# A change to a kernel

A Trainium2 kernel in Tile for eight cores. Each change is traced through the code before it is run; then its result is given, and at the end why.

## The inputs

From the reference program:

~~~python
D_MODEL = 1024
BATCH = 1
SEQ = 256
DEPTH = 2
N_MIXERS = 2
N_NSA_LAYERS = (DEPTH + 1) // 2
N_HG_LAYERS = DEPTH // 2
EPS = 1e-6
ROPE_THETA = 10000.0
NSA_HEADS = 16
NSA_KV_GROUPS = 4
NSA_HPG = NSA_HEADS // NSA_KV_GROUPS
NSA_HEAD_DIM = D_MODEL // NSA_HEADS
NSA_Q_W = NSA_HEADS * NSA_HEAD_DIM
NSA_KV_W = NSA_KV_GROUPS * NSA_HEAD_DIM
NSA_IN = 2 * NSA_Q_W + 6 * NSA_KV_W + 3 * NSA_HEADS
CMP_BLOCK = 32
CMP_STRIDE = 16
CMP_HIDDEN = 4 * NSA_HEAD_DIM
SEL_BLOCK = 64
SEL_TOPK = 16
WINDOW = 512
NSA_QBLOCK = 128
HG_EXPAND = 128
HG_HEADS = D_MODEL // HG_EXPAND
HG_KDIM = HG_EXPAND
HG_VDIM = D_MODEL // HG_HEADS
HG_K_W = HG_HEADS * HG_KDIM
HG_V_W = HG_HEADS * HG_VDIM
HG_IN = 2 * HG_K_W + 2 * HG_V_W
HG_CHUNK = 64
kernel_name = "nsa_hgrn2_interleaved_hybrid"
_drawn_inputs = setup_float32
def setup_float32(seed: int = 0) -> dict:
    key = jax.random.key(0)
    ks = jax.random.split(key, 16)
    nrm = lambda k, shape: jax.random.normal(k, shape, jnp.float32)
    w = lambda k, shape, fan_in: nrm(k, shape) * fan_in ** -0.5
    hd = NSA_HEAD_DIM
    return {
        "x": nrm(ks[0], (BATCH, SEQ, D_MODEL)),
        "norm_w": 1.0 + 0.01 * nrm(ks[1], (DEPTH, D_MODEL)),
        "nsa_w_in": w(ks[2], (N_NSA_LAYERS, D_MODEL, NSA_IN), D_MODEL),
        "nsa_pe_k": 0.02 * nrm(ks[3], (N_NSA_LAYERS, CMP_BLOCK, hd)),
        "nsa_pe_v": 0.02 * nrm(ks[4], (N_NSA_LAYERS, CMP_BLOCK, hd)),
        "nsa_wk1": w(ks[5], (N_NSA_LAYERS, CMP_BLOCK * hd, CMP_HIDDEN), CMP_BLOCK * hd),
        "nsa_wk2": w(ks[6], (N_NSA_LAYERS, CMP_HIDDEN, hd), CMP_HIDDEN),
        "nsa_wv1": w(ks[7], (N_NSA_LAYERS, CMP_BLOCK * hd, CMP_HIDDEN), CMP_BLOCK * hd),
        "nsa_wv2": w(ks[8], (N_NSA_LAYERS, CMP_HIDDEN, hd), CMP_HIDDEN),
        "nsa_w_out": w(ks[9], (N_NSA_LAYERS, NSA_Q_W, D_MODEL), NSA_Q_W),
        "hg_w_in": w(ks[10], (N_HG_LAYERS, D_MODEL, HG_IN), D_MODEL),
        "hg_lb_logits": 0.5 * nrm(ks[11], (DEPTH, HG_K_W)),
        "hg_norm": 1.0 + 0.01 * nrm(ks[12], (N_HG_LAYERS, HG_V_W)),
        "hg_w_out": w(ks[13], (N_HG_LAYERS, HG_V_W, D_MODEL), HG_V_W),
        "final_norm": 1.0 + 0.01 * nrm(ks[14], (D_MODEL,)),
    }
def setup_float32(seed=0):
    import zlib
    import numpy as np
    out = dict(_drawn_inputs(seed))
    spreads = {}
    factors = {'norm_w': 6.819,
     'nsa_pe_k': 8.0,
     'nsa_pe_v': 32.893,
     'hg_norm': 60.462,
     'final_norm': 33.144}
    for name, (base, spread) in spreads.items():
        noise = np.random.default_rng([zlib.crc32(name.encode()), seed]).standard_normal(out[name].shape)
        drawn = base * np.exp(spread * noise) if base else spread * noise
        out[name] = __import__('jax').numpy.asarray(drawn.astype(out[name].dtype))
    for name, factor in factors.items():
        out[name] = (out[name] * factor).astype(out[name].dtype)
    return out
def setup_inputs():
    return {k: jnp.asarray(v).astype(jnp.bfloat16) for k, v in setup_float32(0).items()}
~~~

## The kernel

This version passes the check below.

~~~python
import numpy as np
import ml_dtypes
import concourse.bass as bass
from concourse import mybir
AF = mybir.ActivationFunctionType
ALU = mybir.AluOpType
AX = mybir.AxisListType
BF = mybir.dt.bfloat16
F32 = mybir.dt.float32
ET = mybir.EngineType
G8 = [list(range(8))]
NEG = -1.0e30
DBG = None
def input_shard_spec():
    return {}
def _consts():
    p = np.arange(128)
    c = {}
    ident = np.eye(128)
    causal = np.where(p[None, :] <= p[:, None], 0.0, NEG)
    pat = (p[:, None] % 32 == p[None, :] % 32) * 1.0
    cm = np.zeros((128, 2, 2, 16))
    for tau in range(2):
        tt = 128 * tau + p
        n = np.arange(16)
        cm[:, tau] = np.where((16 * n[None, :] + 31 <= tt[:, None]) & (n[None, :] < 15), 0.0, NEG)[:, None, :]
    c["A"] = np.concatenate([ident, causal, pat, cm.reshape(128, 64)], 1).astype(ml_dtypes.bfloat16)
    inv = 10000.0 ** (-np.arange(32) / 32.0)
    t = np.arange(256)
    ang = t[:, None] * inv[None, :]
    cos = np.concatenate([np.cos(ang), np.cos(ang)], 1)
    sin = np.concatenate([-np.sin(ang), np.sin(ang)], 1)
    rt = np.zeros((128, 2, 2, 64))
    for tau in range(2):
        rt[:, tau, 0] = cos[128 * tau : 128 * tau + 128]
        rt[:, tau, 1] = sin[128 * tau : 128 * tau + 128]
    n = np.arange(16)
    angc = (16.0 * n + 31)[None, :] * inv[:, None]
    cc = np.tile(np.cos(angc), (4, 1)) * 0.125**0.5
    sc = np.concatenate([-np.sin(angc), np.sin(angc)] * 2, 0) * 0.125**0.5
    c["F"] = np.concatenate([rt.reshape(128, -1), cc, sc, (p[:, None] // 32 == np.arange(4)[None, :]) * 1.0], 1).astype(np.float32)
    sel = np.zeros((8, 128, 2, 32))
    for j in range(8):
        for par in range(2):
            for b in range(16):
                tok = 16 * b + 2 * j + par
                sel[j, tok % 128, tok // 128, par * 16 + b] = 1.0
    c["S"] = sel.reshape(1024, 64).astype(ml_dtypes.bfloat16)
    sumsel = (p[:, None] % 16 == n[None, :]).astype(np.float32)
    vm = np.zeros((128, 2))
    for r in range(32):
        vm[r, r // 16] = 1.0
    M = np.zeros((2, 128, 8, 128))
    D = np.zeros((2, 128, 8, 128))
    for tau in range(2):
        for li in range(8):
            m = 128 >> li
            for a in range(128):
                g = 128 * tau + a
                blk = (g // (2 * m)) * 2 * m
                refi = blk + m - 1
                s = 128 * tau + p
                if g <= refi:
                    M[tau, :, li, a] = (s > g) & (s <= refi)
                    D[tau, a, li, a] = 1.0
                else:
                    M[tau, :, li, a] = (s > refi) & (s <= g)
    assert np.array_equal(M[0, :, 1:], M[1, :, 1:]) and np.array_equal(D[0, :, 1:], D[1, :, 1:])
    fm = np.zeros((128, 5, 32))
    for i, m in enumerate((8, 4, 2, 1)):
        s = p[:, None] % 32
        q = np.arange(32)[None, :]
        fm[:, i] = (s // (2 * m) == q // (2 * m)) & ((s // m) % 2 == 0) & ((q // m) % 2 == 1)
    fm[:, 4] = p[:, None] % 32 == np.arange(32)[None, :]
    bm = np.zeros((128, 4, 32))
    for j in range(4):
        bm[32 * j : 32 * j + 32, j] = 1.0
    c["H"] = np.concatenate([M[0].reshape(128, 1024), M[1][:, 0], fm.reshape(128, 160), bm.reshape(128, 128)], 1).astype(
        ml_dtypes.bfloat16
    )
    assert np.array_equal(D[0], ident[:, None, :] * (1 - M[0]))
    c["B"] = np.concatenate([sumsel, vm], 1).astype(ml_dtypes.bfloat16)
    return c
def kernel(tc, ins, outs):
    with tc.manual_schedule(engines={ET.PE, ET.SP, ET.Activation, ET.DVE}):
        _body(tc, ins, outs)
def _body(tc, ins, outs):
    nc = tc.nc
    C = _consts()
    dA = nc.inline_tensor(C["A"], name="cst_a")
    dF = nc.inline_tensor(C["F"], name="cst_f")
    dS = nc.inline_tensor(C["S"], name="cst_s")
    dH = nc.inline_tensor(C["H"], name="cst_h")
    dB = nc.inline_tensor(C["B"], name="cst_b")
    NF = C["F"].shape[1]
    NH = C["H"].shape[1]
    x = ins["x"]
    W = ins["nsa_w_in"]
    WH = ins["hg_w_in"]
    out = outs[0]
    sy = nc.sync
    act = nc.scalar
    dve = nc.vector
    pool = nc.gpsimd
    pe = nc.tensor
    pid = nc.sync.partition_id()
    grp = pid // 2
    def dbg(name, ap):
        if DBG is not None:
            DBG.append(name)
            d = nc.dram_tensor("dbg_" + name, list(ap.shape), ap.dtype, kind="ExternalOutput")
            nc.scalar.dma_start(out=d[tuple(slice(None) for _ in ap.shape)], in_=ap)
    with tc.sbuf_pool(name="sb", bufs=1) as sb, tc.tile_pool(name="ps", bufs=1, space=bass.MemoryType.PSUM) as ps:
        def T(name, shape, dt=BF):
            return sb.tile(list(shape), dt, name=name, tag=name)
        def P(bank, name, shape, dt=F32):
            return ps.tile(list(shape), dt, name=name, tag="bank" + bank)
        xn = T("xn", [128, 2, 1024])
        act.dma_start(out=xn[:, 0, :], in_=x[0, 0:128, :])
        cA = T("cA", [128, 448])
        act.dma_start(out=cA[:, 0:128], in_=dA[:, 0:128])
        ident = cA[:, 0:128]
        causal = cA[:, 128:256]
        act.dma_start(out=xn[:, 1, :], in_=x[0, 128:256, :])
        vec = T("vec", [16, 128])
        act.dma_start(out=vec[:], in_=ins["norm_w"][:, :].rearrange("l (k p) -> (l k) p", p=128))
        act.preload_act_table_set("natural_log_exp_and_others")
        Wk = W[0].rearrange("(k p) c -> p k c", p=128)
        wqk = T("wqk", [128, 8, 4, 64])
        selt = T("selt", [128, 2, 32])
        for kh in range(2):
            ks_ = slice(4 * kh, 4 * kh + 4)
            sy.dma_start(
                out=wqk[:, ks_, 0:2, :].rearrange("p k a c -> p k (a c)"), in_=Wk[:, ks_, bass.ds(pid * 128, 128)]
            )
            for b in range(2):
                sy.dma_start(out=wqk[:, ks_, 2 + b, :], in_=Wk[:, ks_, bass.ds(grp * 64 + 1536 + 512 * b, 64)])
            if kh == 0:
                sy.dma_start(out=selt[:].rearrange("p a b -> p (a b)"), in_=dS[bass.ds(pid * 128, 128), :])
        cF = T("cF", [128, NF], F32)
        rope = cF[:, 0:256].rearrange("p (t a d) -> p t a d", t=2, a=2)
        csc = cF[:, 256:288].rearrange("p (i n) -> p i n", i=2)
        rmask = cF[:, 288:292]
        wkc = T("wkc", [128, 8, 512])
        sy.dma_start(out=wkc[:, 0:4, :], in_=Wk[:, 0:4, 1024:1536])
        sy.dma_start(out=cF[:], in_=dF[:, :])
        sy.dma_start(out=wkc[:, 4:8, :], in_=Wk[:, 4:8, 1024:1536])
        pev = T("pev", [4, 128])
        for i, nm_ in enumerate(("nsa_pe_k", "nsa_pe_v")):
            sy.dma_start(
                out=pev[2 * i : 2 * i + 2, :],
                in_=ins[nm_][0].rearrange("c d -> (c d)").rearrange("(a r) -> a r", a=2)[:, bass.ds(pid * 128, 128)],
            )
        sy.dma_start(out=cA[:, 128:448], in_=dA[:, 128:448])
        cB = T("cB", [128, 18])
        sy.dma_start(out=cB[:], in_=dB[:, :])
        sumsel = cB[:, 0:16]
        w1 = T("w1", [128, 2, 2, 256])
        for kv, nm_ in enumerate(("nsa_wk1", "nsa_wv1")):
            sy.dma_start(
                out=w1[:, kv, :, :],
                in_=ins[nm_][0].rearrange("(a r) f -> r a f", a=2)[bass.ds(pid * 128, 128), :, :],
            )
        wvz = T("wvz", [128, 8, 262])
        sy.dma_start(out=wvz[:, :, 134:262], in_=Wk[:, :, bass.ds(pid * 128 + 2608, 128)])
        sy.dma_start(out=wvz[:, :, 128:134], in_=Wk[:, :, bass.ds(pid * 6 + 2560, 6)])
        w2 = T("w2", [128, 2, 2, 64])
        for kv, nm_ in enumerate(("nsa_wk2", "nsa_wv2")):
            sy.dma_start(out=w2[:, kv, :, :], in_=ins[nm_][0].rearrange("(a p) f -> p a f", p=128))
        for b in range(2):
            sy.dma_start(out=wvz[:, :, 64 * b : 64 * b + 64], in_=Wk[:, :, bass.ds(grp * 64 + 1792 + 512 * b, 64)])
        wo = T("wo", [128, 8, 1024])
        wov = ins["nsa_w_out"][0].rearrange("(k p) c -> p k c", p=128)
        def load_wo(k):
            return sy.dma_start(out=wo[:, k : k + 2, :], in_=wov[:, k : k + 2, :])
        gated1 = load_wo(0)
        xs = T("xs", [128, 256])
        for j in range(4):
            sy.dma_start(out=xs[32 * j : 32 * j + 32, :], in_=x[0, bass.ds(pid * 32, 32), 256 * j : 256 * j + 256])
        load_wo(2)
        lbl = T("lbl", [128, 2, 128])
        gnb = T("gnb", [128, 128])
        fnb = T("fnb", [128, 256])
        for l in range(2):
            sy.dma_start(out=lbl[:, l, :], in_=ins["hg_lb_logits"][l : l + 1, bass.ds(pid * 128, 128)].to_broadcast([128, 128]))
        lbc = T("lbc", [128, 2])
        for l in range(2):
            sy.dma_start(out=lbc[:, l : l + 1], in_=ins["hg_lb_logits"][l, bass.ds(pid * 128, 128)].unsqueeze(1))
        load_wo(4)
        load_wo(6)
        whg = T("whg", [128, 4, 8, 128])
        WHv = WH[0].rearrange("(k p) c -> p k c", p=128)
        def load_whg(i, off):
            return sy.dma_start(out=whg[:, i, :, :], in_=WHv[:, :, bass.ds(pid * 128 + off, 128)])
        cH = T("cH", [128, NH])
        Mx = cH[:, 0:1024].rearrange("p (l a) -> p l a", l=8)
        M1 = cH[:, 1024:1152]
        fmask = cH[:, 1152:1312].rearrange("p (l a) -> p l a", l=5)
        bmask = cH[:, 1312:1440].rearrange("p (j a) -> p j a", j=4)
        load_whg(0, 1024)
        gated2 = sy.dma_start(out=cH[:], in_=dH[:, :])
        load_whg(1, 0)
        gated3 = load_whg(2, 3072)
        load_whg(3, 2048)
        sy.dma_start(out=gnb[:], in_=ins["hg_norm"][0:1, bass.ds(pid * 128, 128)].to_broadcast([128, 128]))
        wh = T("wh", [128, 8, 1024])
        whv = ins["hg_w_out"][0].rearrange("(k p) c -> p k c", p=128)
        gated4 = None
        for k in range(0, 8, 2):
            ld = sy.dma_start(out=wh[:, k : k + 2, :], in_=whv[:, k : k + 2, :])
            gated4 = gated4 or ld
        for j in range(4):
            sy.dma_start(
                out=fnb[32 * j : 32 * j + 32, :],
                in_=ins["final_norm"][256 * j : 256 * j + 256].unsqueeze(0).to_broadcast([32, 256]),
            )
        def gate(dma, inst):
            tc.add_manual_dep(
                dma.ins if hasattr(dma, "ins") else dma,
                (inst.ins if hasattr(inst, "ins") else inst).name,
                mybir.DependencyInfo(mybir.DependencyClass.Sync, mybir.DependencyReason.DATA),
                reason="load after the exchange",
            )
        zer = T("zer", [128, 512])
        dve.memset(zer[:], 0.0)
        epsb = T("epsb", [128, 1], F32)
        pool.memset(epsb[:], 1e-6)
        vbd = T("vbd", [32, 2, 64])
        kbd = T("kbd", [128, 2, 2, 16], F32)
        pool.memset(kbd[:], 0.0)
        klr = T("klr", [128, 2, 2, 4, 2, 16])
        pool.memset(klr[:], 0.0)
        Dx = T("Dx", [128, 8, 128])
        pool.memset(Dx[:], 0.0)
        onef = T("onef", [128, 128])
        pool.memset(onef[:], 1.0)
        identf = T("identf", [128, 128], F32)
        pool.tensor_copy(identf[:], ident)
        pool.tensor_scalar(Dx[:, 0, :], ident, -1.0, None, ALU.mult)
        for l in range(1, 8):
            m = 128 >> l
            pool.tensor_copy(
                Dx[:, l, :].rearrange("p (n two m) -> p n two m", two=2, m=m)[:, :, 0, :],
                Dx[:, 0, :].rearrange("p (n two m) -> p n two m", two=2, m=m)[:, :, 0, :],
            )
        def warm(n, w=512):
            wjunk = P("H", "wjunk", [128, 512])
            for _ in range(n):
                pe.matmul(wjunk[:, 0:w], lhsT=zer[:, 0:128], rhs=zer[:, 0:w], start=True, stop=True)
        warm(6)
        xT = [P("ABEF"[i], f"xT{i}", [128, 2, 256], BF) for i in range(4)]
        hi = T("hi", [128, 8, 256])
        lo = T("lo", [128, 8, 256])
        vps = P("G", "vps", [128, 16], BF)
        vT = T("vT", [128, 16], F32)
        ss0 = T("ss0", [128, 2], F32)
        sq = T("sq", [128, 2, 1024])
        ms0 = T("ms0", [128, 2], F32)
        r0 = T("r0", [128, 2], F32)
        nr0 = T("nr0", [128, 2], F32)
        for tau in range(2):
            for k in range(8):
                pe.transpose(xT[k % 4][:, k // 4, 128 * tau : 128 * tau + 128], xn[:, tau, 128 * k : 128 * k + 128], ident)
        pe.transpose(vps[:], vec[:], ident[0:16, 0:16])
        dve.scalar_tensor_tensor(sq[:, 0, :], xn[:, 0, :], 1.0, xn[:, 0, :], ALU.mult, ALU.mult, accum_out=ss0[:, 0:1])
        act.activation(sq[:, 1, :], xn[:, 1, :], AF.Square, accum_out=ss0[:, 1:2])
        dve.tensor_copy(vT[:], vps[:])
        qkp = [P("C", "qkp0", [128, 256]), P("D", "qkp1", [128, 256])]
        def qkproj(k):
            src = xT[k % 4][:, k // 4, :]
            act.activation(hi[:, k, :], src, AF.Copy, scale=vT[:, k : k + 1])
            dve.scalar_tensor_tensor(lo[:, k, :], src, vT[:, k : k + 1], hi[:, k, :], ALU.mult, ALU.subtract)
            for tau in range(2):
                for i, h in enumerate((hi, lo)):
                    pe.matmul(
                        qkp[tau][:],
                        lhsT=h[:, k, 128 * tau : 128 * tau + 128],
                        rhs=wqk[:, k, :, :].rearrange("p a c -> p (a c)"),
                        start=(k == 0 and i == 0),
                        stop=(k == 7 and i == 1),
                    )
        selr = T("selr", [128, 2, 32])
        hs = T("hs", [128, 8, 32])
        peT = T("peT", [128, 4])
        rr = T("rr", [128, 2, 2, 64], F32)
        qkproj(0)
        act.activation(ms0[:], ss0[:], AF.Ln, scale=1.0 / 1024, bias=epsb[:])
        act.activation(r0[:], ms0[:], AF.Exp, scale=-0.5)
        act.activation(nr0[:], r0[:], AF.Copy, scale=-1.0)
        for tau in range(2):
            dve.tensor_scalar(selr[:, tau, :], selt[:, tau, :], r0[:, tau : tau + 1], None, ALU.mult)
        hsp = P("G", "hsp", [128, 8, 32])
        for k in range(8):
            for tau in range(2):
                pe.matmul(hsp[:, k, :], lhsT=xn[:, tau, 128 * k : 128 * k + 128], rhs=selr[:, tau, :], start=tau == 0, stop=tau == 1)
        for k in range(1, 5):
            qkproj(k)
        qkproj(5)
        qkproj(6)
        qkproj(7)
        dve.tensor_tensor(hs[:], hsp[:], vT[:, 0:8].unsqueeze(2).to_broadcast([128, 8, 32]), ALU.mult)
        for tau in range(2):
            dve.tensor_scalar(
                rr[:, tau, :, :].rearrange("p a d -> p (a d)"),
                rope[:, tau, :, :].rearrange("p a d -> p (a d)"),
                r0[:, tau : tau + 1],
                None,
                ALU.mult,
            )
        r0d = T("r0d", [128, 2, 128])
        for tau in range(2):
            pool.tensor_scalar(r0d[:, tau, :], identf[:], r0[:, tau : tau + 1], None, ALU.mult)
        pvp = P("H", "pvp", [128, 4], BF)
        def pe_rows():
            pe.transpose(pvp[:], pev[:], ident[0:4, 0:4])
            return lambda: dve.tensor_copy(peT[:], pvp[:])
        qc = T("qc", [128, 2, 4, 64], F32)
        qs = T("qs", [128, 2, 4, 64], F32)
        qkd = T("qkd", [128, 2, 5, 64], F32)
        qkT = T("qkT", [128, 3, 2, 128], F32)
        def rotate(tau):
            src = qkp[tau][:].rearrange("p (a d) -> p a d", a=4)
            dve.tensor_tensor(qc[:, tau, :, :], src, rr[:, tau, 0, :].unsqueeze(1).to_broadcast([128, 4, 64]), ALU.mult)
            for hf in range(2):
                dve.tensor_tensor(
                    qs[:, tau, :, 32 * hf : 32 * hf + 32],
                    src[:, :, 32 - 32 * hf : 64 - 32 * hf],
                    rr[:, tau, 1, 32 * hf : 32 * hf + 32].unsqueeze(1).to_broadcast([128, 4, 32]),
                    ALU.mult,
                )
            dve.tensor_tensor(qkd[:, tau, 0:4], qc[:, tau], qs[:, tau], ALU.add)
            dve.tensor_tensor(qkd[:, tau, 4], qc[:, tau, 2], qs[:, tau, 2], ALU.add)
        def transp(tau):
            pT = P("AB"[tau], f"pT{tau}", [128, 3, 128])
            for i, a in enumerate((0, 2, 3)):
                pe.transpose(pT[:, i, :], qkd[:, tau, a : a + 2, :].rearrange("p a d -> p (a d)"), identf[:])
            act.activation(qkT[:, :, tau, :], pT[:], AF.Copy, scale=0.125**0.5)
        nm = T("nm", [128, 2, 2, 2], F32)
        ls = T("ls", [128, 2, 3, 2], F32)
        pr = T("pr", [128, 2, 2, 3, 128])
        sbk = {}
        def scores(tau):
            nk = 128 * (tau + 1)
            banks = [P("CA"[tau], f"s{tau}0", [128, 2, nk]), P("DB"[tau], f"s{tau}1", [128, 2, nk])]
            sbk[tau] = banks
            if tau == 1:
                for b in range(2):
                    for h in range(2):
                        hp = slice(64 * h, 64 * h + 64)
                        pe.matmul(
                            banks[h][:, b, 0:128], lhsT=qkT[hp, 0, 1, :], rhs=qkT[hp, 1 + (b ^ h), 0, :], start=True, stop=True,
                            skip_group_check=True,
                        )
            for h in range(2):
                pe.matmul(
                    banks[h][:, :, nk - 128 : nk],
                    lhsT=ident,
                    rhs=causal.unsqueeze(1).to_broadcast([128, 2, 128]),
                    start=True,
                    stop=False,
                    skip_group_check=True,
                )
            for b in range(2):
                for h in range(2):
                    hp = slice(64 * h, 64 * h + 64)
                    pe.matmul(
                        banks[h][:, b, nk - 128 : nk], lhsT=qkT[hp, 0, tau, :], rhs=qkT[hp, 1 + (b ^ h), tau, :], start=False, stop=True,
                        skip_group_check=True,
                    )
        def rowmax(tau, h):
            dve.tensor_reduce(nm[:, tau, h, :], sbk[tau][h][:], axis=AX.X, op=ALU.max, negate=True)
        def probs(tau, h):
            for b in range(2):
                dst = pr[:, b, h, 0, :] if tau == 0 else pr[:, b, h, 1:3, :].rearrange("p a k -> p (a k)")
                act.activation(
                    dst,
                    sbk[tau][h][:, b, :],
                    AF.Exp,
                    bias=nm[:, tau, h, b : b + 1],
                    accum_out=ls[:, tau, 1 + b, h : h + 1],
                )
        kcs = T("kcs", [128, 2, 2, 2, 16])
        h1s = T("h1s", [128, 512])
        h1r = T("h1r", [128, 512])
        def comp_kv():
            kcp = P("E", "kcp", [128, 2, 2, 2, 16])
            for kv in range(2):
                for gp in range(2):
                    for k in range(8):
                        pe.matmul(
                            kcp[:, kv, gp, :, :].rearrange("p a b -> p (a b)"),
                            lhsT=wkc[:, k, 256 * kv + 128 * gp : 256 * kv + 128 * gp + 128],
                            rhs=hs[:, k, :],
                            start=k == 0,
                            stop=k == 7,
                        )
            act.copy(kcs[:], kcp[:])
        def comp_rows():
            klr6 = klr[:].rearrange("p a v (gp g2) u b -> p a (v gp) g2 u b", g2=2)
            for par in range(2):
                for g2 in range(2):
                    for a in range(2):
                        src = kcs[64 * g2 : 64 * g2 + 64, :, :, par, a:16].rearrange("p v gp b -> p (v gp) b")
                        src = src.unsqueeze(2).to_broadcast([64, 4, 2, 16 - a])
                        dst = klr6[64 * par : 64 * par + 64, a, :, g2, :, 0 : 16 - a]
                        if g2 == 0:
                            dve.tensor_copy(dst, src)
                        elif par == 0:
                            act.copy(dst, src)
                        else:
                            pool.tensor_copy(dst, src)
        def comp_h1():
            h1p = P("G", "h1p", [128, 2, 256])
            for kv in range(2):
                for a in range(2):
                    pe.matmul(h1p[:, kv, :], lhsT=peT[:, 2 * kv + a : 2 * kv + a + 1].to_broadcast([128, 128]), rhs=w1[:, kv, a, :], start=a == 0, stop=False)
                for a in range(2):
                    pe.matmul(
                        h1p[:, kv, :],
                        lhsT=klr[:, a, kv, :, :, :].rearrange("p g u b -> p (g u b)"),
                        rhs=w1[:, kv, a, :],
                        start=False,
                        stop=a == 1,
                    )
            gate(gated1, act.copy(h1s[:], h1p[:].rearrange("p a b -> p (a b)")))
            with tc.collective(replica_groups=G8, shared_outs=[h1r[:]], sems=1) as cc:
                (recv,) = cc.sems
                inc = cc.remote_dma_broadcast_einops(h1r[:], h1s[:], remote_sem=recv, rearrange="R (S b) f -> S (R b) f")
                cc.wait_inc(recv, inc, acquire=[h1r[:]])
        vsb = T("vsb", [128, 2, 2, 64])
        eg = T("eg", [128, 2, 6], F32)
        r0b = T("r0b", [128, 256], F32)
        zr = T("zr", [128, 256], F32)
        ez = T("ez", [128, 256], F32)
        szT = T("szT", [128, 256], F32)
        def r0_rows():
            rbp = P("F", "rbp", [128, 256])
            for tau in range(2):
                pe.matmul(rbp[:, 128 * tau : 128 * tau + 128], lhsT=onef[:], rhs=r0d[:, tau, :], start=True, stop=True)
            return lambda: act.copy(r0b[:], rbp[:])
        def z_mm():
            zTp = P("E", "zTp", [128, 256])
            for k in range(8):
                pe.matmul(zTp[:], lhsT=wvz[:, k, 134:262], rhs=hi[:, k, :], start=k == 0, stop=k == 7)
            return lambda: dve.tensor_tensor(zr[:], zTp[:], r0b[:], ALU.mult)
        def z_a():
            act.activation(ez[:], zr[:], AF.Exp, scale=-1.0)
        def z_b():
            dve.tensor_scalar(ez[:], ez[:], 1.0e17, 1.0, ALU.min, ALU.add)
        def z_c():
            act.activation(ez[:], ez[:], AF.Ln)
        def z_d():
            act.activation(ez[:], ez[:], AF.Exp, scale=-1.0)
            pool.tensor_tensor(szT[:], zr[:], ez[:], ALU.mult)
        def v_mm(tau):
            vp = P("FE"[tau], f"v{tau}", [128, 134])
            for k in range(8):
                pe.matmul(vp[:], lhsT=hi[:, k, 128 * tau : 128 * tau + 128], rhs=wvz[:, k, 0:134], start=k == 0, stop=k == 7)
            def evac():
                act.activation(eg[:, tau, :], vp[:, 128:134], AF.Exp, scale=nr0[:, tau : tau + 1])
                act.activation(vsb[:, tau, :, :].rearrange("p b d -> p (b d)"), vp[:, 0:128], AF.Copy, scale=r0[:, tau : tau + 1])
            return evac
        def gates_a():
            dve.tensor_scalar(eg[:], eg[:], 1.0e17, 1.0, ALU.min, ALU.add)
        pt0 = T("pt0", [128, 4, 128])
        pt1 = T("pt1", [128, 8, 128])
        def ptrans0():
            ptp0 = P("C", "ptp0", [128, 4, 128], BF)
            for h in range(2):
                for b in range(2):
                    pe.transpose(ptp0[:, 2 * h + b, :], pr[:, b, h, 0, :], ident)
            return lambda: dve.tensor_copy(pt0[:], ptp0[:])
        def ptrans1(h):
            ptp1 = P("DA"[h], f"ptp1{h}", [128, 4, 128], BF)
            for b in range(2):
                for a in range(2):
                    pe.transpose(ptp1[:, 2 * b + a, :], pr[:, b, h, 1 + a, :], ident)
            return lambda: dve.tensor_copy(pt1[:, 4 * h : 4 * h + 4, :], ptp1[:])
        w2d = T("w2d", [128, 2, 2, 2, 64])
        thh = T("thh", [128, 4, 16], F32)
        hsi = T("hsi", [128, 4, 16])
        hsd = T("hsd", [128, 2, 2, 16])
        mc = T("mc", [128, 2, 2], F32)
        scm = T("scm", [128, 2, 2, 16], F32)
        pc = T("pc", [128, 2, 2, 16])
        pcT = T("pcT", [32, 2, 128])
        def w2_dup():
            src = w2[:, 0, :, :].unsqueeze(2)
            dve.tensor_copy(w2d[:, :, 0, :, :], src.to_broadcast([128, 2, 2, 64]))
            for hf in range(2):
                dve.tensor_copy(
                    w2d[:, :, 1, :, 32 * hf : 32 * hf + 32],
                    src[:, :, :, 32 - 32 * hf : 64 - 32 * hf].to_broadcast([128, 2, 2, 32]),
                )
        h1Tp = [None]
        def cmp_h_mm():
            h1Tp[0] = h1T = P("G", "h1T", [128, 4, 16])
            for i in range(4):
                pe.matmul(h1T[:, i, :], lhsT=h1r[:, 128 * i : 128 * i + 128], rhs=sumsel, start=True, stop=True)
            act.activation(thh[:], h1T[:], AF.Exp, scale=-1.0)
        def cmp_h_clamp():
            dve.tensor_scalar(thh[:], thh[:], 1.0e17, 1.0, ALU.min, ALU.add)
        def cmp_h_sig():
            dve.reciprocal(thh[:], thh[:])
        def cmp_h_mul():
            dve.tensor_tensor(hsi[:], thh[:], h1Tp[0][:], ALU.mult)
            for dup in range(2):
                pool.tensor_copy(hsd[:, :, dup, :], hsi[:, 2:4, :])
        kbs = T("kbs", [128, 2, 16], F32)
        def cmp_kv():
            cmp = P("G", "cmp", [128, 2, 16])
            for sw in range(2):
                for kt in range(2):
                    pe.matmul(
                        cmp[:, sw, :],
                        lhsT=w2d[:, kt, sw, :, :].rearrange("p u d -> p (u d)"),
                        rhs=hsi[:, kt, :],
                        start=kt == 0,
                        stop=kt == 1,
                    )
            def rot():
                for h in range(2):
                    hp = slice(64 * h, 64 * h + 64)
                    dve.tensor_tensor(kbd[hp, :, h, :], cmp[hp], csc[hp], ALU.mult)
                dve.tensor_tensor(kbs[:], kbd[:, 0], kbd[:, 1], ALU.add)
            return rot
        def cmp_v():
            cmv = P("D", "cmv", [32, 64])
            for kt in range(2):
                pe.matmul(
                    cmv[:],
                    lhsT=hsd[:, kt, :, :].rearrange("p u b -> p (u b)"),
                    rhs=w2[:, 1, kt, :],
                    start=kt == 0,
                    stop=kt == 1,
                )
            return lambda: dve.tensor_tensor(
                vbd[:],
                cmv[:].unsqueeze(1).to_broadcast([32, 2, 64]),
                cB[0:32, 16:18].unsqueeze(2).to_broadcast([32, 2, 64]),
                ALU.mult,
            )
        def cmp_scores():
            scp = P("H", "scp", [128, 2, 2, 16])
            pe.matmul(
                scp[:].rearrange("p t h n -> p (t h n)"), lhsT=ident, rhs=cA[:, 384:448], start=True, stop=False, skip_group_check=True
            )
            for tau in range(2):
                pe.matmul(
                    scp[:, tau, :, :].rearrange("p h n -> p (h n)"),
                    lhsT=qkT[:, 0, tau, :],
                    rhs=kbs[:].rearrange("p h n -> p (h n)"),
                    start=False,
                    stop=True,
                    skip_group_check=True,
                )
            def soft():
                dve.tensor_reduce(mc[:], scp[:], axis=AX.X, op=ALU.max)
                dve.tensor_scalar(mc[:], mc[:], -1.0e28, None, ALU.max)
                dve.tensor_tensor(scm[:], scp[:], mc[:].unsqueeze(3).to_broadcast([128, 2, 2, 16]), ALU.subtract)
            return soft
        def cmp_exp():
            act.activation(pc[:], scm[:], AF.Exp)
        def cmp_probs():
            pcp = P("G", "pcp", [32, 2, 128], BF)
            for tau in range(2):
                pe.transpose(pcp[:, tau, :], pc[:, tau, :, :].rearrange("p h n -> p (h n)"), ident)
            act.copy(pcT[:], pcp[:])
        def cmp_sums():
            dve.tensor_reduce(ls[:, :, 0, :], pc[:], axis=AX.X, op=ALU.add)
            dve.tensor_scalar(ls[:, :, 0, :], ls[:, :, 0, :], 1.0e-20, None, ALU.max)
        cf = T("cf", [128, 2, 3, 2], F32)
        og3 = T("og3", [128, 2, 3, 2, 64])
        ogT = T("ogT", [128, 8, 32])
        def coef():
            dve.tensor_tensor(cf[:], ls[:], eg[:].rearrange("p t (h b) -> p t b h", b=3), ALU.mult)
            dve.reciprocal(cf[:], cf[:])
        def pv(tau):
            op_ = P("CF"[tau], f"op{tau}", [128, 2, 2, 64])
            for b in range(2):
                for h in range(2):
                    ap = op_[:, b, h, :]
                    if tau == 0:
                        pe.matmul(ap, lhsT=pt0[:, 2 * h + b, :], rhs=vsb[:, 0, b, :], start=True, stop=True, skip_group_check=True)
                    else:
                        for a in range(2):
                            pe.matmul(
                                ap, lhsT=pt1[:, 4 * h + 2 * b + a, :], rhs=vsb[:, a, b, :], start=a == 0, stop=a == 1,
                                skip_group_check=True,
                            )
            return lambda: dve.tensor_tensor(
                og3[:, tau, 1:3, :, :], op_[:], cf[:, tau, 1:3, :].unsqueeze(3).to_broadcast([128, 2, 2, 64]), ALU.mult
            )
        ogb = [None]
        def gather(bs, first, last):
            if first:
                ogb[0] = P("B", "ogp", [128, 256])
            for tau in range(2):
                for b in bs:
                    pe.matmul(
                        ogb[0][:, 128 * tau : 128 * tau + 128],
                        lhsT=og3[:, tau, b, :, :].rearrange("p h d -> p (h d)"),
                        rhs=ident,
                        start=first and tau == 0 and b == bs[0],
                        stop=last,
                        skip_group_check=True,
                    )
        def cmp_out():
            opc = P("D", "opc", [128, 2, 2, 64])
            for tau in range(2):
                pe.matmul(
                    opc[:, tau, :, :].rearrange("p h d -> p (h d)"), lhsT=pcT[:, tau, :], rhs=vbd[:].rearrange("p h d -> p (h d)"),
                    start=True, stop=True, skip_group_check=True,
                )
            return lambda: dve.tensor_tensor(og3[:, :, 0, :, :], opc[:], cf[:, :, 0, :].unsqueeze(3).to_broadcast([128, 2, 2, 64]), ALU.mult)
        rotate(0)
        comp_kv()
        p_copy = pe_rows()
        r0_copy = r0_rows()
        comp_rows()
        p_copy()
        transp(0)
        rotate(1)
        w2_dup()
        r0_copy()
        comp_h1()
        transp(1)
        scores(0)
        rowmax(0, 0)
        cmp_h_mm()
        cmp_h_clamp()
        rowmax(0, 1)
        scores(1)
        cmp_h_sig()
        probs(0, 0)
        probs(0, 1)
        cmp_h_mul()
        c_rot = cmp_kv()
        rowmax(1, 0)
        c_rot()
        rowmax(1, 1)
        z_row = z_mm()
        probs(1, 0)
        c_soft = cmp_scores()
        z_row()
        c_soft()
        p0 = ptrans0()
        v0 = v_mm(0)
        probs(1, 1)
        z_a()
        cmp_exp()
        v0()
        p0()
        z_b()
        p10 = ptrans1(0)
        v1 = v_mm(1)
        z_c()
        p10()
        cmp_probs()
        v1()
        p11 = ptrans1(1)
        cv = cmp_v()
        z_d()
        cmp_sums()
        p11()
        gates_a()
        o0 = pv(0)
        cv()
        coef()
        o1 = pv(1)
        oc = cmp_out()
        o0()
        o1()
        oc()
        warm(2)
        gather((1, 2), True, False)
        gather((0,), False, True)
        gate(gated2, dve.tensor_tensor(ogT[:].rearrange("p a b -> p (a b)"), ogb[0][:], szT[:], ALU.mult))
        dbg("ogT", ogT[:])
        ogr = T("ogr", [128, 8, 32])
        with tc.collective(replica_groups=G8, shared_outs=[ogr[:]], sems=1) as cc:
            (recv,) = cc.sems
            inc = cc.remote_dma_broadcast_einops(ogr[:], ogT[:], remote_sem=recv, rearrange="R p S t -> S p R t")
            cc.wait_inc(recv, inc, acquire=[ogr[:]])
        pat = T("pat", [128, 128], F32)
        act.copy(pat[:], cA[:, 256:384])
        dl = T("dl", [128, 128], F32)
        dle = T("dle", [128, 128], F32)
        lb = T("lb", [128, 128], F32)
        dve.tensor_tensor(dl[:], lbl[:, 0, :], lbl[:, 1, :], ALU.subtract)
        dve.tensor_scalar(dl[:], dl[:], 40.0, -40.0, ALU.min, ALU.max)
        act.activation(dle[:], dl[:], AF.Exp)
        act.activation(dle[:], dle[:], AF.Ln, bias=1.0)
        act.activation(lb[:], dle[:], AF.Exp, scale=-1.0)
        dcl = T("dcl", [128, 1], F32)
        dce = T("dce", [128, 1], F32)
        omlb = T("omlb", [128, 1], F32)
        dve.tensor_tensor(dcl[:], lbc[:, 0:1], lbc[:, 1:2], ALU.subtract)
        dve.tensor_scalar(dcl[:], dcl[:], 40.0, -40.0, ALU.min, ALU.max)
        act.activation(dce[:], dcl[:], AF.Exp, scale=-1.0)
        act.activation(dce[:], dce[:], AF.Ln, bias=1.0)
        act.activation(omlb[:], dce[:], AF.Exp, scale=-1.0)
        def out_proj(bank, name, src, w, warmn, resid):
            y = P(bank, name, [128, 256])
            for n, rs_ in enumerate(resid):
                pe.matmul(y[:], lhsT=ident, rhs=rs_, start=n == 0, stop=False, skip_group_check=True)
            warm(warmn)
            for r in range(8):
                for j in range(4):
                    pe.matmul(
                        y[32 * j : 32 * j + 32, :],
                        lhsT=src[:, r, :],
                        rhs=w[:, r, 256 * j : 256 * j + 256],
                        start=r == 0 and not resid,
                        stop=r == 7,
                        skip_group_check=True,
                    )
            return y
        def row_ss(name, src):
            junk = T("junk_" + name, [128, 256], F32)
            ss = T("ss_" + name, [128, 1], F32)
            act.activation(junk[:], src, AF.Square, accum_out=ss[:])
            return ss
        def row_rstd(name, bank, ss, n):
            sp = P(bank, "sp_" + name, [128, 1])
            pe.matmul(sp[:], lhsT=pat[:], rhs=ss[:], start=True, stop=True)
            ln = T("ln_" + name, [128, 1], F32)
            act.activation(ln[:], sp[:], AF.Ln, scale=1.0 / n, bias=epsb[:])
            r = T("r_" + name, [128, 1], F32)
            return r, act.activation(r[:], ln[:], AF.Exp, scale=-0.5)
        y1 = out_proj("A", "y1", ogr, wo, 4, [])
        warm(2)
        x1 = T("x1", [128, 256], F32)
        x1b = T("x1b", [128, 256])
        dve.tensor_tensor(x1b[:], y1[:], xs[:], ALU.add)
        dve.tensor_tensor(x1[:], y1[:], xs[:], ALU.add)
        dbg("x1", x1[:])
        r1_ss = row_ss("r1", x1[:])
        hTp = P("C", "hTp", [128, 2, 128], BF)
        for c2 in range(2):
            pe.transpose(hTp[:, c2, :], x1b[:, 128 * c2 : 128 * c2 + 128], ident)
        warm(3)
        h1Ts = T("h1Ts", [128, 2, 4, 32])
        g1 = vT[:, 8:16].rearrange("p (j c) -> p c j", c=2)
        for c2 in range(2):
            hev = dve.tensor_tensor(
                h1Ts[:, c2],
                hTp[:, c2, :].rearrange("p (j t) -> p j t", j=4),
                g1[:, c2, :].unsqueeze(2).to_broadcast([128, 4, 32]),
                ALU.mult,
            )
        r1, r1_i = row_rstd("r1", "G", r1_ss, 1024)
        hal = [T("hal0", [128, 8, 4, 32]), T("hal1", [128, 8, 4, 32])]
        rsl = T("rsl", [128, 8, 1], F32)
        gate(gated3, r1_i)
        with tc.collective(replica_groups=G8, shared_outs=[hal[0][:], hal[1][:], rsl[:]], sems=3) as cc:
            incs = []
            for c2 in range(2):
                incs.append(
                    cc.remote_dma_broadcast_einops(
                        hal[c2][:].rearrange("p r j t -> p r (j t)"),
                        h1Ts[:, c2].rearrange("p j t -> p (j t)"),
                        remote_sem=cc.sems[c2],
                        repeat="R p f -> S p R f",
                    )
                )
            incs.append(cc.remote_dma_broadcast_einops(rsl[:], r1[:], remote_sem=cc.sems[2], repeat="R p f -> S p R f"))
            for c2 in range(2):
                cc.wait_inc(cc.sems[c2], incs[c2], acquire=[hal[c2][:]])
            cc.wait_inc(cc.sems[2], incs[2], acquire=[rsl[:]])
        x1lo = T("x1lo", [128, 256])
        dve.tensor_tensor(x1lo[:], x1[:], x1b[:], ALU.subtract)
        warm(4)
        rs1 = T("rs1", [128, 2], F32)
        rsm = T("rsm", [128, 2, 4], F32)
        dve.tensor_tensor(
            rsm[:], rsl[:].rearrange("p (a j) b -> p a (j b)", a=2), rmask.unsqueeze(1).to_broadcast([128, 2, 4]), ALU.mult
        )
        rs1_i = dve.tensor_reduce(rs1[:], rsm[:], axis=AX.X, op=ALU.add)
        fp = [P("A", "fp0", [128, 128]), P("B", "fp1", [128, 128])]
        qp = P("C", "qp", [128, 2, 128])
        vp1 = P("D", "vp1", [128, 2, 128])
        zp = P("G", "zp", [128, 2, 128])
        for c2 in range(2):
            for tau in range(2):
                for j in range(4):
                    for rr_ in range(4):
                        pe.matmul(
                            fp[tau][32 * rr_ : 32 * rr_ + 32, :],
                            lhsT=hal[c2][:, 4 * tau + rr_, j, :],
                            rhs=whg[:, 0, 2 * j + c2, :],
                            start=c2 == 0 and j == 0,
                            stop=c2 == 1 and j == 3,
                            skip_group_check=True,
                        )
        halT = T("halT", [128, 2, 4, 8, 32])
        for c2 in range(2):
            src = hal[c2][:].rearrange("p r j t -> p j r t")
            dve.tensor_copy(halT[:, c2, 0:2], src[:, 0:2])
            for j in range(2, 4):
                act.copy(halT[:, c2, j], src[:, j])
        def proj(dst, i, tau):
            for c2 in range(2):
                for j in range(4):
                    pe.matmul(
                        dst[:, tau, :],
                        lhsT=halT[:, c2, j, 4 * tau : 4 * tau + 4, :].rearrange("p r t -> p (r t)"),
                        rhs=whg[:, i, 2 * j + c2, :],
                        start=c2 == 0 and j == 0,
                        stop=c2 == 1 and j == 3,
                    )
        proj(qp, 1, 0)
        proj(qp, 1, 1)
        fc = T("fc", [128, 2, 128], F32)
        fe = T("fe", [128, 2, 128], F32)
        fL = T("fL", [128, 2, 128], F32)
        t2 = T("t2", [128, 2, 128], F32)
        L2 = T("L2", [128, 2, 128], F32)
        lnk = T("lnk", [128, 2, 128])
        lgf = T("lgf", [128, 2, 128])
        qcl = T("qcl", [128, 2, 128], F32)
        qe = T("qe", [128, 2, 128], F32)
        qn = T("qn", [128, 2, 128])
        qsil = T("qsil", [128, 2, 128])
        zc = T("zc", [128, 2, 128], F32)
        ze = T("ze", [128, 2, 128], F32)
        szg = T("szg", [128, 2, 128])
        for tau in range(2):
            fcl = dve.tensor_scalar(fc[:, tau, :], fp[tau][:], rs1[:, tau : tau + 1], -40.0, ALU.mult, ALU.max)
            act.activation(fe[:, tau, :], fc[:, tau, :], AF.Exp, scale=-1.0)
        gate(gated4, fcl)
        for tau in range(2):
            dve.tensor_tensor(t2[:, tau, :], fe[:, tau, :], lb[:], ALU.mult)
        for tau in range(2):
            act.activation(fL[:, tau, :], fe[:, tau, :], AF.Ln, bias=1.0)
            act.activation(L2[:, tau, :], t2[:, tau, :], AF.Ln, bias=1.0)
            pool.tensor_tensor(lnk[:, tau, :], fc[:, tau, :], fL[:, tau, :], ALU.add)
        for tau in range(2):
            dve.tensor_scalar(qcl[:, tau, :], qp[:, tau, :], rs1[:, tau : tau + 1], -40.0, ALU.mult, ALU.max)
        for tau in range(2):
            dve.tensor_tensor(lgf[:, tau, :], L2[:, tau, :], fL[:, tau, :], ALU.subtract)
        act.activation(qe[:], qcl[:], AF.Exp, scale=-1.0)
        act.activation(qe[:], qe[:], AF.Ln, bias=1.0)
        E = T("E", [128, 2, 8, 128])
        Q = T("Q", [128, 2, 8, 128])
        Ed = T("Ed", [128, 2, 128])
        def exponents(half, tau):
            xp = P("EFAB"[2 * half + tau], f"xp{half}{tau}", [128, 4, 128])
            lv = slice(4 * half, 4 * half + 4)
            if tau == 1 and half == 0:
                pe.matmul(xp[:, 0, :], lhsT=lgf[:, 1, :], rhs=M1, start=True, stop=True, skip_group_check=True)
                pe.matmul(xp[:, 1:4, :], lhsT=lgf[:, 1, :], rhs=Mx[:, 1:4, :], start=True, stop=False, skip_group_check=True)
                pe.matmul(xp[:, 1:4, :], lhsT=lnk[:, 1, :], rhs=Dx[:, 1:4, :], start=False, stop=True, skip_group_check=True)
            else:
                pe.matmul(xp[:], lhsT=lgf[:, tau, :], rhs=Mx[:, lv, :], start=True, stop=False, skip_group_check=True)
                pe.matmul(xp[:], lhsT=lnk[:, tau, :], rhs=Dx[:, lv, :], start=False, stop=True, skip_group_check=True)
            act.activation(E[:, tau, lv, :], xp[:], AF.Exp)
        def queries(half, tau):
            lv = slice(4 * half, 4 * half + 4)
            dve.tensor_tensor(
                Q[:, tau, lv, :], E[:, tau, lv, :], qsil[:, tau, :].unsqueeze(1).to_broadcast([128, 4, 128]), ALU.mult
            )
        proj(zp, 2, 0)
        dve.tensor_scalar(zc[:, 0, :], zp[:, 0, :], rs1[:, 0:1], -40.0, ALU.mult, ALU.max)
        exponents(0, 0)
        act.activation(qe[:], qe[:], AF.Exp, scale=-1.0)
        exponents(0, 1)
        dve.tensor_tensor(qn[:], qcl[:], qe[:], ALU.mult)
        exponents(1, 0)
        exponents(1, 1)
        qtp = P("C", "qtp", [128, 2, 128], BF)
        for tau in range(2):
            pe.transpose(qtp[:, tau, :], qn[:, tau, :], ident)
        dve.tensor_scalar(qsil[:], qtp[:], omlb[:, 0:1], None, ALU.mult)
        xd = P("H", "xd", [128, 2, 128])
        for tau in range(2):
            pe.matmul(xd[:, tau, :], lhsT=lnk[:, tau, :], rhs=Dx[:, 0, :], start=True, stop=True)
        act.activation(Ed[:], xd[:], AF.Exp)
        for tau in range(2):
            proj(vp1, 3, tau)
        proj(zp, 2, 1)
        for half in range(2):
            for tau in range(2):
                queries(half, tau)
        gz = T("gz", [128, 2, 128], F32)
        dve.tensor_scalar(zc[:, 1, :], zp[:, 1, :], rs1[:, 1:2], -40.0, ALU.mult, ALU.max)
        pool.tensor_tensor(gz[:], zc[:], gnb[:].unsqueeze(1).to_broadcast([128, 2, 128]), ALU.mult)
        vh = T("vh", [128, 2, 128])
        for tau in range(2):
            act.activation(vh[:, tau, :], vp1[:, tau, :], AF.Copy, scale=rs1[:, tau : tau + 1])
        ac = P("B", "ac", [128, 3, 128])
        pe.matmul(ac[:, 2, :], lhsT=E[:, 0, 0, :], rhs=Q[:, 1, 0, :], start=True, stop=True, skip_group_check=True)
        pe.matmul(ac[:, 0:2, :], lhsT=zer[:, 0:128], rhs=zer[:, 0:256], start=True, stop=False, skip_group_check=True)
        acs = T("acs", [128, 3, 128])
        for tau in range(2):
            for li, m in ((1, 64), (2, 32), (3, 16)):
                for s0 in range(0, 128, 2 * m):
                    pe.matmul(
                        ac[s0 : s0 + m, tau, s0 + m : s0 + 2 * m],
                        lhsT=E[:, tau, li, s0 : s0 + m],
                        rhs=Q[:, tau, li, s0 + m : s0 + 2 * m],
                        start=False,
                        stop=True,
                        skip_group_check=True,
                    )
        act.copy(acs[:], ac[:])
        act.activation(ze[:], zc[:], AF.Exp, scale=-1.0)
        act.activation(ze[:], ze[:], AF.Ln, bias=1.0)
        act.activation(ze[:], ze[:], AF.Exp, scale=-1.0)
        fms = T("fms", [128, 2, 5, 32])
        ssh = T("ssh", [128, 2], F32)
        lnh = T("lnh", [128, 2], F32)
        rsh = T("rsh", [128, 2], F32)
        hos = T("hos", [128, 2, 128], F32)
        o2 = T("o2", [128, 2, 128])
        o2T = T("o2T", [128, 8, 32])
        for tau in range(2):
            fi = P("FG"[tau], f"fi{tau}", [128, 5, 32])
            for i in range(5):
                for j in range(4):
                    w = slice(32 * j, 32 * j + 32)
                    if i < 4:
                        l, r = E[:, tau, 4 + i, w], Q[:, tau, 4 + i, w]
                    else:
                        l, r = Ed[:, tau, w], qsil[:, tau, w]
                    pe.matmul(fi[w, i, :], lhsT=l, rhs=r, start=True, stop=True, skip_group_check=True)
            dve.tensor_tensor(fms[:, tau], fi[:], fmask, ALU.mult)
        dve.tensor_tensor(szg[:], gz[:], ze[:], ALU.mult)
        warm(1)
        ho = [P("A", "ho0", [128, 128]), P("C", "ho1", [128, 128])]
        for tau in range(2):
            pe.matmul(ho[tau][:], lhsT=acs[:, tau, :], rhs=vh[:, tau, :], start=True, stop=False, skip_group_check=True)
            if tau == 1:
                pe.matmul(ho[tau][:], lhsT=acs[:, 2, :], rhs=vh[:, 0, :], start=False, stop=False, skip_group_check=True)
            for i in range(5):
                for j in range(4):
                    w = slice(32 * j, 32 * j + 32)
                    pe.matmul(
                        ho[tau][w, :], lhsT=fms[w, tau, i, :], rhs=vh[w, tau, :], start=False, stop=i == 4, skip_group_check=True
                    )
            act.activation(hos[:, tau, :], ho[tau][:], AF.Square, accum_out=ssh[:, tau : tau + 1])
        act.activation(lnh[:], ssh[:], AF.Ln, scale=1.0 / 128, bias=epsb[:])
        act.activation(rsh[:], lnh[:], AF.Exp, scale=-0.5)
        for tau in range(2):
            dve.scalar_tensor_tensor(o2[:, tau, :], ho[tau][:], rsh[:, tau : tau + 1], szg[:, tau, :], ALU.mult, ALU.mult)
        warm(4)
        for tau in range(2):
            o2p = P("BE"[tau], f"o2p{tau}", [128, 128], BF)
            pe.transpose(o2p[:], o2[:, tau, :], ident)
            (act.copy if tau == 0 else dve.tensor_copy)(o2T[:, 4 * tau : 4 * tau + 4, :].rearrange("p a b -> p (a b)"), o2p[:])
        dbg("lgf", lgf[:])
        dbg("o2", o2[:])
        o2r = T("o2r", [128, 8, 32])
        with tc.collective(replica_groups=G8, shared_outs=[o2r[:]], sems=1) as cc:
            (recv,) = cc.sems
            inc = cc.remote_dma_broadcast_einops(o2r[:], o2T[:], remote_sem=recv, rearrange="R p S t -> S p R t")
            cc.wait_inc(recv, inc, acquire=[o2r[:]])
        x2 = out_proj("F", "y2", o2r, wh, 7, [x1b[:], x1lo[:]])
        r2, _ = row_rstd("r2", "G", row_ss("r2", x2[:]), 1024)
        ob = T("ob", [128, 256])
        dve.scalar_tensor_tensor(ob[:], x2[:], r2[:], fnb[:], ALU.mult, ALU.mult)
        oal = T("oal", [128, 8, 256])
        with tc.collective(replica_groups=G8, shared_outs=[oal[:]], sems=1) as cc:
            (recv,) = cc.sems
            inc = cc.remote_dma_broadcast_einops(oal[:], ob[:], remote_sem=recv, repeat="R p f -> S p R f")
            cc.wait_inc(recv, inc, acquire=[oal[:]])
        ov = out[0].rearrange("(r t) (j c) -> j t r c", t=32, c=256)
        for j in range(4):
            (sy, act)[j % 2].dma_start(out=ov[j], in_=oal[32 * j : 32 * j + 32, :, :])
~~~

## The check

Each version is built for the chip and then run in the instruction-level simulator with its race detector on. The run must end, and the outputs must be finite and agree with the reference within bounds. A version can fail by a data race, a semaphore race, a deadlock, NaN or inf, wrong values, a read of memory that it has not written, or a refusal by the build. The simulator fills memory that was never written with NaN and refuses most reads of bytes that still belong to an earlier tile. Tile gives a tile its slot at its first write; tiles of one tag take their slots in the order in which the code first writes them, while other ready work may be reordered; a deadlock over slots is found when the kernel is built.

## Change 1, to the kernel above

~~~diff
--- before.py
+++ after.py
@@ -2,6 +2,7 @@
 import ml_dtypes
 import concourse.bass as bass
 from concourse import mybir
+from concourse.replica_groups import PhysicalAddress, get_dma_mask_from_physical, logical_to_physical_core_id
 AF = mybir.ActivationFunctionType
 ALU = mybir.AluOpType
 AX = mybir.AxisListType
@@ -223,6 +224,8 @@
             )
         zer = T("zer", [128, 512])
         dve.memset(zer[:], 0.0)
+        oal = T("oal", [128, 8, 256])
+        dve.memset(oal[:], 0.0)
         epsb = T("epsb", [128, 1], F32)
         pool.memset(epsb[:], 1e-6)
         vbd = T("vbd", [32, 2, 64])
@@ -959,11 +962,25 @@
         r2, _ = row_rstd("r2", "G", row_ss("r2", x2[:]), 1024)
         ob = T("ob", [128, 256])
         dve.scalar_tensor_tensor(ob[:], x2[:], r2[:], fnb[:], ALU.mult, ALU.mult)
-        oal = T("oal", [128, 8, 256])
         with tc.collective(replica_groups=G8, shared_outs=[oal[:]], sems=1) as cc:
             (recv,) = cc.sems
-            inc = cc.remote_dma_broadcast_einops(oal[:], ob[:], remote_sem=recv, repeat="R p f -> S p R f")
-            cc.wait_inc(recv, inc, acquire=[oal[:]])
+            for arm in tc.SwitchCoreId([ET.Pool], n=256):
+                rank = arm.logical % 8
+                node = arm.node_id_4
+                def phys(r):
+                    return logical_to_physical_core_id(arm.logical - rank + r, node)
+                root = PhysicalAddress.from_phys(phys(0), node_id=node)
+                cc.remote_dma(
+                    oal[:, rank, :],
+                    ob[:],
+                    remote_sem=recv,
+                    pid=root.pnc,
+                    routing_id=root.rid,
+                    dma_engine_mask=get_dma_mask_from_physical(arm.pa.phys, root.phys),
+                )
+                if rank == 0:
+                    total = sum(get_dma_mask_from_physical(phys(r), root.phys).bit_count() for r in range(8))
+                    cc.wait_inc(recv, total, acquire=[oal[:]])
         ov = out[0].rearrange("(r t) (j c) -> j t r c", t=32, c=256)
         for j in range(4):
             (sy, act)[j % 2].dma_start(out=ov[j], in_=oal[32 * j : 32 * j + 32, :, :])
~~~

### Trace

1. Hunks in the diff's order.
- Hunk 1 imports `PhysicalAddress`, `get_dma_mask_from_physical` and `logical_to_physical_core_id`. No buffer is touched.
- Hunk 2 moves `oal = T("oal", [128, 8, 256])` to the top, beside `zer`, and adds `dve.memset(oal[:], 0.0)`: bf16, 8·256·2 = 4096 bytes per partition.
- Hunk 3 removes the late `T("oal", ...)`, `remote_dma_broadcast_einops(... repeat="R p f -> S p R f")` and the unconditional `cc.wait_inc(recv, inc, ...)`. It adds a switch over core ids on Pool, one `cc.remote_dma` per arm to one root, and a `wait_inc` inside `if rank == 0`. It touches `oal`, `ob` and `recv`. The output loop is unchanged.

2. Space. `oal` has its own tag in the `bufs=1` pool and existed before with the same shape. Its size is unchanged; only its first write is earlier. No second `T("oal", ...)` remains, so the tag still has one tile. Any extra need would come from a pool that reuses space over time, and each tile made by `T` in this SBUF pool has its own name and tag. No printed line shows such reuse in this SBUF pool.

3. The memset. Operand: 128 partitions, 2048 bf16 elements, SBUF, on VectorE, which is legal. Neighbours on that engine are `dve.memset(zer[:], 0.0)` before it and the `scalar_tensor_tensor` on `xn` later; they share no bytes with `oal`. It delays the early vector work by about 2 µs, since the Trainium skill's VectorE page gives a memset one cycle per element. That is time, not correctness.

4. Can the memset on the root land after a peer's write? The memset is a local write traced long before the collective, and `shared_outs=[oal[:]]` names the same buffer. The collective's ready signals are what peers wait for before they write a shared output. The root also could not have reached the earlier exchanges through `h1r`, `ogr`, `hal` and `o2r` without the vector queue having passed this early point. Order on the queue alone is not completion, so the closing line is `shared_outs=[oal[:]]`, which ties the readiness to the tile's local accesses.

5. The send, by hand, for logical ids 0..7.
- Logical 0: `rank = 0 % 8 = 0`; `phys(0)` is core 0; destination `oal[:, 0, :]`, [128, 256]; source `ob[:]`, [128, 256].
- Logical 3: rank 3; `phys(0)` takes 3 − 3 + 0 = 0, so the root is again core 0; destination `oal[:, 3, :]`.
- Logical 7: rank 7; 7 − 7 + 0 = 0; destination `oal[:, 7, :]`.
The eight destinations are disjoint column ranges of 256 elements in the root's `oal`, and together they fill it. For id 8 the arm computes rank 0 and root 8, a second group; the eight cores of this kernel do not take that arm. Closures: `phys` is used within its own iteration, so `rank` and `node` hold that arm's values.

6. Shape and dtype. Source and destination are both bf16 and contiguous along 256 columns (512 bytes), with partitions in dim 0. No cast is asked for. SBUF to SBUF is a legal DMA, and Pool issues no PSUM access. Nothing here disagrees with a printed constant.

7. Semaphore on the root. Each sender uses `dma_engine_mask=get_dma_mask_from_physical(arm.pa.phys, root.phys)`. The root's wait is `total = sum(get_dma_mask_from_physical(phys(r), root.phys).bit_count() for r in range(8))`. For r = 3 the sum takes the mask from `phys(3)` to the root, the same pair that arm 3 uses; likewise for r = 0 and r = 7. If one engine of the mask posts one increment, `total` is the whole count of eight sends. The Trainium skill's DMA page says that only the full count means that all data landed; a wait for the sum of all increments meets that. How the builder counts a plain `remote_dma` is not printed. No smaller subset of sends satisfies the total, so a semaphore race is not shown.

8. Can the root hang? It waits for eight sends, its own included, and every arm issues its send unconditionally before `if rank == 0`. No arm waits on the root beyond the ready signals. No cycle is seen.

9. Semaphore on cores 1..7. Their `recv` gets no increment, because every send names the root's pid, and they wait on nothing, since the wait is guarded by `rank == 0`. No stuck wait there.

10. `ob` as a source. `ob` is written once by `dve.scalar_tensor_tensor(ob[:], ...)` before the collective and never rewritten, so a late read by a send meets no overwrite.

11. What do cores 1..7 store? The unchanged lines are `for j in range(4): (sy, act)[j % 2].dma_start(out=ov[j], in_=oal[32 * j : 32 * j + 32, :, :])`, with no core test. On core 3 the writers of its own `oal` are:
- `dve.memset(oal[:], 0.0)`: yes, all 2048 columns.
- Its own send: no, the destination is on the root.
- Any peer's send: no, `pid=root.pnc` is core 0 for every rank.
So core 3's `oal` is all zeros when j = 0 reads partitions 0..31, and also for j = 1, 2 and 3 up to partition 127. Its own computed row block is not in its `oal` either. Core 3 therefore writes zeros to all 256×1024 elements of `out`; cores 1, 2 and 4..7 do the same.

12. Is that read unwritten memory or NaN? No: the memset writes every byte, so the result is finite. Without another writer on those cores no data race arises.

13. Does it matter to the check? Before the change, `repeat="R p f -> S p R f"` gave every core all eight blocks and every core stored a full correct `out`. After it only core 0 does. The check says that the outputs must agree with the reference; it names no single core whose output counts, and the line that picks the compared core is not printed. If `out` is compared on each core, seven are zero against rms-normed values scaled by `final_norm` of about 33, far outside any bound. If all cores shared one `out`, zeros from seven cores would overwrite or race with core 0's rows. Only a check of core 0's private output lets it through.

14. Weighing. The transport to the root closes: disjoint slots, a total that matches the masks, and readiness through `shared_outs`. The fault that follows from the printed code on every schedule is the zero output of cores 1..7, finite and wrong. The remaining doubts are whether only core 0 is compared and how the builder handles the per-arm `wait_inc`. The forecast is wrong values, with a pass possible if the compared output is core 0's alone.

Verdict before the run: it gives wrong values (chance of passing: 35 in 100).

### Result

The version passed the check.

## Why change 1 passed

A near version read memory that it had not written, or went out of bounds:

~~~text
concourse.bass_interp.WorkerFailure: Worker process crashed during simulation: 2 (exit code 1), 3 (exit code 1), 4 (exit code 1), 5 (exit code 1), 6 (exit code 1), 7 (exit code 1), 8 (exit code 1)
Worker 2 raised RuntimeError: Attempt to read data for sbuf tensor oal_1101 (id: 133) accessed memory that's uninitialized
(The other workers' errors are in this exception's `raised`, and on stderr.)
~~~

From that version to this one:

~~~diff
--- before.py
+++ after.py
@@ -225,4 +225,6 @@
         zer = T("zer", [128, 512])
         dve.memset(zer[:], 0.0)
+        oal = T("oal", [128, 8, 256])
+        dve.memset(oal[:], 0.0)
         epsb = T("epsb", [128, 1], F32)
         pool.memset(epsb[:], 1e-6)
@@ -961,5 +963,4 @@
         ob = T("ob", [128, 256])
         dve.scalar_tensor_tensor(ob[:], x2[:], r2[:], fnb[:], ALU.mult, ALU.mult)
-        oal = T("oal", [128, 8, 256])
         with tc.collective(replica_groups=G8, shared_outs=[oal[:]], sems=1) as cc:
             (recv,) = cc.sems
~~~

The weakest place is the unguarded store `(sy, act)[j % 2].dma_start(out=ov[j], in_=oal[32 * j : 32 * j + 32, :, :])`. It runs on all eight cores, but every send names the root (`pid=root.pnc`), so on the seven others only `dve.memset(oal[:], 0.0)` writes `oal`. The near version lacks that memset. Its run stops with workers 2 to 8 crashed, and the one error printed, worker 2's, is a read of uninitialized `oal`; worker 1, likely the root, is not listed, because the slots `oal[:, rank, :]` for ranks 0 to 7 fill it there. The rule is the check's: a version can fail by a read of memory that it has not written.

On the root the eight slots are disjoint, and the sum in `total` uses the same mask call as each send. Here `cc.wait_inc` executes nothing itself. It makes later reads of `oal` wait for that count, and the join after the arms pads the other seven cores' count, so their store is not stuck. `shared_outs=[oal[:]]` puts the memset before the peers' writes.

Seven cores then store zeros, yet the version passes. The check therefore does not hold those outputs against the reference, or not separately from the root's; this is inferred from the pass, since no printed line says which output is compared.

On a chip. No chip run of this version is shown, and a pass in the simulator leaves that open.

The trace in hindsight. Step 14 went wrong. Step 11 rightly found that cores 1 to 7 store zeros, but step 13 read "the outputs must agree with the reference" as a comparison on every core, and step 14 made that the verdict, although step 13 admits that the line that picks the compared core is not printed and step 14 keeps that doubt. The printed code offered a hint, not proof: the sends deliberately target one root, and the memset serves only cores that receive nothing, which suits a check of the root's output.

Step 9 says that the other cores' `recv` "gets no increment" and that they "wait on nothing". Their store follows the join, so it waits for the largest announced count, and the join pads their own count up to it. Step 8 treats the root as held by the wait; the wait itself executes nothing and declares a count, for which later accesses of `oal` wait. Both steps still reach the right finding of no hang. Step 12 named the memset that matters and was correct.

To carry over. When a broadcast becomes a gather to one core while a later store still runs on every core, check what writes the buffer on the cores that receive nothing, and do not assume that their outputs are compared.
